# A change to a kernel

A Trainium2 kernel in Tile for eight cores. Each change is traced through the code before it is run; then its result is given, and at the end why.

## The inputs

From the reference program:

~~~python
D_MODEL = 1024
BATCH = 1
SEQ = 512
DEPTH = 2
CTX_LEN = 256
GRID_W = 64
D_MIX = D_MODEL
D_S5 = D_MIX // 2
D_LRU = D_MIX - D_S5
S5_GROUP_CH = 16
S5_GROUPS = D_S5 // S5_GROUP_CH
S5_STATE = 64
LRU_HEADS = 8
LRU_HEAD_DIM = D_LRU // LRU_HEADS
LRU_CONV = 4
LRU_PAD = (2, 1)
LRU_C = 8.0
D_FF = 2816
FFN_CONV = 3
N_DIR = 2
N_MOD = 6
LN_EPS = 1e-6
DEEPNORM_ALPHA = (2 * DEPTH) ** 0.25
DEEPNORM_BETA = (8 * DEPTH) ** -0.25
kernel_name = "hybrid_s5_rglru_convffn_deepnorm_dit"
~~~

The reference program's inputs, by name, type and shape, before any split over the cores:

~~~text
x: bfloat16 [1, 512, 1024]
c: bfloat16 [1, 1024]
ctx: bfloat16 [1, 256, 1024]
c_ctx: bfloat16 [1024]
w_mod: bfloat16 [2, 1024, 6144]
b_mod: bfloat16 [2, 6144]
w_in: bfloat16 [2, 1024, 1536]
s5_lam_re: bfloat16 [2, 2, 32, 64]
s5_lam_im: bfloat16 [2, 2, 32, 64]
s5_log_dt: bfloat16 [2, 2, 32]
s5_b_re: bfloat16 [2, 2, 32, 64, 16]
s5_b_im: bfloat16 [2, 2, 32, 64, 16]
s5_c_re: bfloat16 [2, 2, 32, 16, 64]
s5_c_im: bfloat16 [2, 2, 32, 16, 64]
s5_d: bfloat16 [2, 512]
s5_w_glu: bfloat16 [2, 512, 512]
s5_b_glu: bfloat16 [2, 512]
lru_conv_w: bfloat16 [2, 4, 512]
lru_conv_b: bfloat16 [2, 512]
lru_w_a: bfloat16 [2, 2, 8, 64, 64]
lru_b_a: bfloat16 [2, 2, 512]
lru_w_x: bfloat16 [2, 2, 8, 64, 64]
lru_b_x: bfloat16 [2, 2, 512]
lru_lam: bfloat16 [2, 2, 512]
w_out: bfloat16 [2, 1024, 1024]
ln1_g: bfloat16 [2, 1024]
ln1_b: bfloat16 [2, 1024]
ffn_w_up: bfloat16 [2, 1024, 5632]
ffn_conv_w: bfloat16 [2, 3, 3, 2816]
ffn_conv_b: bfloat16 [2, 2816]
ffn_w_down: bfloat16 [2, 2816, 1024]
ln2_g: bfloat16 [2, 1024]
ln2_b: bfloat16 [2, 1024]
~~~

## The kernel

This version passes the check below. Parts that the changes do not touch are left out, as marked.

~~~python
import math
import numpy as np
import concourse.bass as bass
from concourse import mybir
AF = mybir.ActivationFunctionType
ALU = mybir.AluOpType
f32 = mybir.dt.float32
bf = mybir.dt.bfloat16
i32 = mybir.dt.int32
MUL, ADD, SUB = ALU.mult, ALU.add, ALU.subtract
ALPHA = 4.0 ** 0.25
EPS = 1e-6
TWO_PI = 2.0 * math.pi
G8 = [list(range(8))]
NTX, NTC, NT = 64, 32, 96
# ... lines 16 to 30 left out
def kernel(tc, ins, outs):
    with tc.sbuf_pool(name="const", bufs=1) as cp, tc.sbuf_pool(name="work", bufs=1) as wp, \
            tc.psum_pool(name="ps", bufs=8) as pp:
        Kern(tc, ins, outs, cp, wp, pp).run()
class Kern:
    def __init__(self, tc, ins, outs, cp, wp, pp):
        self.tc, self.nc, self.ins, self.outs = tc, tc.nc, ins, outs
        self.cp, self.wp, self.pp = cp, wp, pp
        self.L = ins["w_in"].shape[0]
    def bank(self, shape, dt=f32, name="pb"):
        return self.pp.tile(shape, dt, name=name, tag="b")
# ... lines 42 to 48 stand in the diff
            (recv,) = cc.sems
            cc.remote_dma_broadcast_einops(out_ap, in_ap, remote_sem=recv, **kw)
            cc.wait_inc(recv, 16, acquire=[out_ap])
    def pump(self, n=10000):
        while n > 0 and self.bg:
            try:
                if next(self.bg[0]) == "tail":
                    return
                n -= 1
            except StopIteration:
                self.bg.pop(0)
    def gate(self, tile_ap, src_ap):
        self.nc.scalar.copy(tile_ap, src_ap)
    def run(self):
        E = mybir.EngineType
        with self.tc.manual_schedule(engines={E.PE, E.Activation, E.DVE, E.Pool}):
            self.body()
    def body(self):
        L = self.L
        self.bg = []
# ... lines 69 to 91 stand in the diff
            self.inproj(l, nt)
            self.mixers(l, last)
            nt2 = NTX if last else NT
            self.glu_out(l, nt2)
            self.close_stage(l, nt2, 2, "up")
            if not last:
# ... lines 98 to 100 left out
            if not last:
# ... lines 102 to 104 left out
    def zeros(self):
        nc, cp = self.nc, self.cp
        self.R1 = cp.tile([128, 8, 9, 32], bf, name="R1")
        self.R2 = cp.tile([128, 8, 9, 32], bf, name="R2")
        self.bp = cp.tile([128, 8, 32], bf, name="bpad")
        self.A1 = cp.tile([128, 4, 8, 32], bf, name="A1p")
        self.XL = cp.tile([128, 774], bf, name="XL")
# ... lines 112 to 122 stand in the diff
        self.nc.vector.tensor_copy(cols[:, 0:n], p[:])
    def load_first(self):
        nc, ins, cp, L = self.nc, self.ins, self.cp, self.L
# ... lines 126 to 133 left out
        ib = cp.tile([128, 256], bf, name="identb")
        self.identb, self.selP = ib[:, 0:128], ib[0:16, 128:256]
        rm = self.rm
        nc.sync.dma_start(out=rm[0:8, :], in_=ins["c"][0].rearrange("(k p) -> k p", p=128))
        nc.sync.dma_start(out=rm[8:16, :], in_=ins["c_ctx"][:].rearrange("(k p) -> k p", p=128))
        nc.scalar.dma_start(out=ib[:], in_=idb[:, :])
        nc.scalar.dma_start(out=rm[16:16 + 6 * L, :], in_=ins["b_mod"][:, :].rearrange("l (k p) -> (l k) p", p=128))
        wm = cp.tile([128, L, 8, 768], bf, name="wmod", tag="big2")
        self.wmod = [wm[:, l] for l in range(L)]
        self.xrow = self.wp.tile([96, 1024], bf, name="xrow", tag="PB", bufs=1)
        nc.sync.dma_start(out=self.xrow[0:64, :], in_=ins["x"][0])
        nc.sync.dma_start(out=self.xrow[64:96, :], in_=ins["ctx"][0])
        self.load_mod(0)
        self.colM = cp.tile([128, 32], f32, name="colM")
        self.rows_to_cols(rm, 32, self.colM)
        self.onesf = cp.tile([128, 96], f32, name="onesf")
        nc.vector.memset(self.onesf[:], 1.0 / 1024.0)
        self.ones_c = cp.tile([128, 1], bf, name="ones_c")
        nc.vector.memset(self.ones_c[:], 1.0 / 1024.0)
        s4 = np.zeros((4, 2, 128), np.float32)
# ... lines 154 to 160 stand in the diff
        nc.vector.memset(self.ones1[:], 1.0)
        self.junk = cp.tile([128, 1], f32, name="junk")
# ... lines 163 to 169 stand in the diff
            self.nc.sync.dma_start(out=self.wmod[l][:, k:k + 4, :], in_=src[:, k:k + 4, :])
    def load_s5(self):
        nc, ins, cp, L = self.nc, self.ins, self.cp, self.L
# ... lines 173 to 181 left out
        swt = nc.inline_tensor(sw.astype(ml_dtypes.bfloat16), name="swap_bf")
        idf = nc.inline_tensor(np.eye(128, dtype=np.float32), name="ident_f")
        self.rs = rs = cp.tile([32, 128], bf, name="rowS")
        for i, nm in enumerate(("s5_lam_re", "s5_lam_im")):
            nc.gpsimd.dma_start(out=rs[8 * L * i:8 * L * (i + 1), :].rearrange("r (h p) -> r h p", h=2),
                                in_=ins[nm][:, :, :, :].rearrange("l d g p -> (l d g) p").unsqueeze(1).to_broadcast([8 * L, 2, 64]))
        self.logdt = cp.tile([1, 8 * L], bf, name="logdt")
        nc.gpsimd.dma_start(out=self.logdt[:], in_=ins["s5_log_dt"][:, :, :].rearrange("l d g -> (l d g)").unsqueeze(0))
        self.crow = cp.tile([128, self.n_row], f32, name="crow")
# ... lines 191 to 199 stand in the diff
        nc.gpsimd.dma_start(out=A[r:r + 4 * L, :].rearrange("r (h p) -> r h p", h=2),
                            in_=ins["lru_conv_w"][:, :, :].rearrange("l j p -> (l j) p").unsqueeze(1).to_broadcast([4 * L, 2, 64]))
        r += 4 * L
        self.acol["cb"] = r
        nc.gpsimd.dma_start(out=A[r:r + L, :].rearrange("r (h p) -> r h p", h=2),
                            in_=ins["lru_conv_b"][:, :].unsqueeze(1).to_broadcast([L, 2, 64]))
        r += L
        for nm in ("lru_b_a", "lru_b_x", "lru_lam"):
            self.acol[nm] = r
            nc.gpsimd.dma_start(out=A[r:r + L, :].rearrange("l (d p) -> l d p", d=2), in_=ins[nm][:, :, :])
            r += L
        self.acol["D"] = r
        src = ins["s5_d"][:, :].rearrange("l (q p) -> (l q) p", q=2)
        nc.gpsimd.dma_start(out=A[r:r + 2 * L, :].rearrange("r (t p) -> r t p", t=4),
# ... lines 214 to 226 stand in the diff
        self.sgn = cp.tile([128, 2], f32, name="sgn")
        nc.vector.memset(self.sgn[0:64, 0:1], -1.0)
        nc.vector.memset(self.sgn[64:128, 0:1], 1.0)
        nc.vector.memset(self.sgn[0:64, 1:2], 1.0)
        nc.vector.memset(self.sgn[64:128, 1:2], -1.0)
# ... lines 232 to 235 left out
    def load_lru(self):
        nc, ins, cp, L = self.nc, self.ins, self.cp, self.L
        self.colA = cp.tile([128, 32], f32, name="colA")
# ... lines 239 to 253 stand in the diff
        for nm in ("ln1_g", "ln1_b", "ln2_g", "ln2_b"):
            nc.sync.dma_start(out=B[r:r + 8 * L, :], in_=ins[nm][:, :].rearrange("l (k p) -> (l k) p", p=128))
            r += 8 * L
        w = ins["ffn_conv_w"]
        self.bcol["fw"] = r
        for m in range(2):
            nc.sync.dma_start(out=B[r + 9 * L * m:r + 9 * L * (m + 1), :],
# ... lines 261 to 263 left out
        nc.sync.dma_start(out=B[r:r + 9 * L, 0:96], in_=w[:, :, :, 256:352].rearrange("l a b p -> (l a b) p"))
        r += 9 * L
        self.bcol["fb"] = r
        for m in range(2):
            nc.sync.dma_start(out=B[r + L * m:r + L * (m + 1), :], in_=ins["ffn_conv_b"][:, 128 * m:128 * m + 128])
        r += 2 * L
        self.bcol["fb2"] = r
        nc.sync.dma_start(out=B[r:r + L, 0:96], in_=ins["ffn_conv_b"][:, 256:352])
        self.colB = cp.tile([128, 128], f32, name="colB")
        self.rowB = B
# ... lines 274 to 278 left out
    def load_win(self, l):
        nc, cp = self.nc, self.cp
        t = cp.tile([128, 8, 256], bf, name="win", tag="win")
        src = self.ins["w_in"][l].rearrange("(k p) n -> p k n", p=128)
        for j, base in enumerate((0, 1024, 512, 512)):
            nc.sync.dma_start(out=t[:, :, 64 * j:64 * j + 64], in_=src[:, :, bass.ds(self.pid * 64 + base, 64)])
        self.win[l] = t
    def load_layer(self, l, gate):
        nc, cp, ins = self.nc, self.cp, self.ins
# ... lines 288 to 300 left out
    def load_up(self, l, gate):
        nc, cp, ins = self.nc, self.cp, self.ins
# ... lines 303 to 306 left out
        for j, base in enumerate((0, 2816)):
            nc.sync.dma_start(out=wu[:, :, 352 * j:352 * j + 352], in_=src[:, :, bass.ds(self.pid * 352 + base, 352)])
        self.wupt = wu
    def load_down(self, l, half, gate):
        nc, cp, ins = self.nc, self.cp, self.ins
        wd = cp.tile([128, 8, 3, 512], bf, name="wdown", tag=f"big{half + 1}")
        if gate is not None:
            self.gate(wd[0:1, 0, :, 0:1], gate.unsqueeze(2).to_broadcast([1, 3, 1]))
        src = ins["ffn_w_down"][l].rearrange("(r f) n -> f r n", f=352)[:, :, 512 * half:512 * half + 512]
        for m in range(3):
            mm = 128 if m < 2 else 96
            nc.sync.dma_start(out=wd[0:mm, :, m, :], in_=src[128 * m:128 * m + mm])
        self.wdown[half] = wd
    def silu(self):
        nc, cp, L = self.nc, self.cp, self.L
        th = cp.tile([128, 16], f32, name="sil_t")
# ... lines 323 to 330 left out
    def mod(self, l):
        nc, cp, L = self.nc, self.cp, self.L
        p = self.bank([128, 6, 2], f32, "pmod")
        for i in range(6):
            for k in range(8):
                nc.tensor.matmul(p[:, i, :], self.wmod[l][:, k, 128 * i:128 * i + 128], self.sil[:, k, :],
                                 start=(k == 0), stop=(k == 7))
        b = 16 + 6 * l
        nc.vector.tensor_tensor(out=self.mods[:, l, :].rearrange("p (i j) -> p i j", j=2), in0=p[:],
                                in1=self.colM[:, b:b + 6].unsqueeze(2).to_broadcast([128, 6, 2]), op=ADD)
        self.exchange(self.MOD[:, l, :].rearrange("p (r f) -> p r f", r=8), self.mods[:, l, :], repeat="R p f -> S p R f")
# ... lines 342 to 344 left out
        nc, cp, L = self.nc, self.cp, self.L
        V, n = nc.vector, 8 * L
# ... lines 347 to 352 left out
        V.tensor_tensor(out=GV[:, :, :, 1], in0=g, in1=g, op=MUL)
        V.scalar_tensor_tensor(out=GV[:, :, :, 2], in0=g, scalar=2.0, in1=GV[:, :, :, 3], op0=MUL, op1=MUL)
        V.tensor_tensor(out=GV[:, :, :, 4], in0=b, in1=b, op=MUL)
# ... lines 356 to 360 left out
        V.tensor_scalar(out=SV[:, :, 0, 1:4], in0=fl(GV[:])[:, :, 0:3], scalar1=1.0 / 1024, scalar2=None, op0=MUL)
        V.scalar_tensor_tensor(out=SV[:, :, 1, 2:4], in0=fl(GV[:])[:, :, 1:3], scalar=1.0 / 1024, in1=SV[:, :, 0, 2:4],
                               op0=MUL, op1=SUB)
# ... lines 364 to 369 left out
        V.tensor_reduce(out=self.KC[:], in_=p[:].rearrange("p n m c -> p n c m"), axis=mybir.AxisListType.X, op=ADD)
        self.AG = cp.tile([128, 2, 2, n], f32, name="AGB")
        V.tensor_scalar(out=self.AG[:], in0=ln, scalar1=ALPHA, scalar2=None, op0=MUL)
    def vectors(self, l, q):
        nc, cp, L = self.nc, self.cp, self.L
        V = nc.vector
# ... lines 376 to 378 left out
        V.tensor_scalar(out=AV[:, :, :, 2], in0=self.modv(l, q + 1), scalar1=1.0, scalar2=None, op0=ADD)
# ... lines 380 to 393 left out
        nc, cp = self.nc, self.cp
# ... lines 395 to 406 left out
    def send(self, parts, nt, rows_fn, first=None, between=None):
        cp, wp = self.cp, self.wp
        self.H = [wp.tile([128, 8, 4, nt], bf, name=f"H{h}", tag=f"H{h}", bufs=1) for h in range(2)]
        self.Rw = wp.tile([16, 8, nt], bf, name="Rw", tag="Rw", bufs=1)
        Hf = [h[:].rearrange("p r k n -> p r (k n)") for h in self.H]
        with self.tc.collective(replica_groups=G8, shared_outs=[Hf[0], Hf[1], self.Rw[:]], sems=3) as cc:
            def rows(rw):
                cc.remote_dma_broadcast_einops(self.Rw[:], rw[:], remote_sem=cc.sems[2], repeat="R p f -> S p R f")
                cc.wait_inc(cc.sems[2], 16, acquire=[self.Rw[:]])
            if first is not None:
                rows(first)
            for h in range(2):
                hs = parts(h)
                cc.remote_dma_broadcast_einops(Hf[h], hs[:].rearrange("p k n -> p (k n)"), remote_sem=cc.sems[h],
                                               repeat="R p f -> S p R f")
                cc.wait_inc(cc.sems[h], 16, acquire=[Hf[h]])
            if first is None:
                rows(rows_fn())
    def token_scales(self, nt):
        self.PB = self.wp.tile([128, 768], f32, name="PB", tag="PB", bufs=1)
        self.rhs_rows = [self.Rw[0:8, :, a:b] for j, a, b in self.segs(nt)]
        for j, a, b in self.segs(nt):
            n = 8 * (b - a)
            p = self.bank([128, n], f32, "pPB")
            self.nc.tensor.matmul(p[:].rearrange("p (r n) -> p r n", r=8), self.selP, self.Rw[:, :, a:b], start=True, stop=True)
            self.nc.scalar.copy(self.PB[:, 512 * j:512 * j + n], p[:])
    def squares(self, t, h, nt):
        nc = self.nc
        s = slice(4 * h, 4 * h + 4)
        nc.scalar.copy(self.tb[:, s, :], t[:, s, 0:nt])
        nc.scalar.activation(self.sq[:, s, :], t[:, s, 0:nt], AF.Square)
    def col1(self, nm, n=1, dt=f32):
        return self.wp.tile([96, n], dt, name=nm, tag="c_" + nm, bufs=1)
    def std(self, D, nt, out, meanwhile=None):
        V = self.nc.vector
        ve, R = self.col1("ve"), self.wp.tile([96, 1], f32, name="rstd", tag="c_rstd", bufs=4)
        V.tensor_scalar(out=ve[0:nt], in0=D, scalar1=0.0, scalar2=EPS, op0=ALU.min, op1=SUB)
# ... lines 444 to 450 left out
        V = nc.vector
# ... lines 452 to 465 left out
    def token_rows(self, nt, ln, between=None, before=None):
        nc = self.nc
        V = nc.vector
# ... lines 469 to 479 left out
        else:
            kc = self.KC[0:nt, ln, :]
            nC, w3, u, E2, nM2, D2 = (self.col1(x, n)[0:nt] for x, n in
# ... lines 483 to 496 left out
            s2 = self.col1("s2")[0:nt]
            R2 = self.std(D2, nt, s2, shifted)
# ... lines 499 to 506 left out
        V.tensor_tensor(out=be[0:nt, 9:10], in0=P, in1=be[0:nt, 8:9], op=SUB)
        if between is not None:
            between()
        pr = self.bank([16, nt], f32, "prow")
        nc.tensor.matmul(pr[:], be[0:nt, :], self.identb[0:nt, 0:nt], start=True, stop=True)
        rw = self.wp.tile([16, nt], bf, name="rows", tag="rows", bufs=1)
        V.tensor_copy(rw[:], pr[:])
        return rw
    def new_squares(self, nt):
        self.tb = self.wp.tile([128, 8, nt], bf, name="tb16", tag="w1", bufs=9)
        self.sq = self.wp.tile([128, 8, nt], bf, name="sq16", tag="sq16", bufs=1)
    def scaled(self, t, h, nt):
        nc = self.nc
        hs = self.wp.tile([128, 4, nt], bf, name="hs", tag="hs", bufs=2)
        s = slice(4 * h, 4 * h + 4)
        for j, a, b in self.segs(nt):
# ... lines 523 to 537 stand in the diff
        nc = self.nc
        s = slice(4 * h, 4 * h + 4)
        G = self.modv(l, gq)
        for j, a, b in self.segs(nt):
            nc.vector.tensor_tensor(out=t[:, s, a:b], in0=self.mix[h][:, :, a:b],
                                    in1=G[:, s, j:j + 1].to_broadcast([128, 4, b - a]), op=MUL)
        nc.vector.tensor_tensor(out=t[:, s, :], in0=t[:, s, :], in1=self.XA[:, s, 0:nt], op=ADD)
    def close_stage(self, l, nt, gq, key):
        nc = self.nc
        V = nc.vector
        n, idx = (0, l) if gq == 2 else (1, self.L + l)
        t = self.tmp([128, 8, nt], f32, "dn")
        self.new_squares(nt)
        self.warm(AF.Sqrt)
        def part(h):
            self.residual(l, nt, gq, h, t)
            hs = self.scaled(t, h, nt)
            self.squares(t, h, nt)
            return hs
        if key == "up":
            before, begin, rest = None, (lambda: self.up_begin(0, nt)), (lambda: self.up_half(1, (0, 1)))
        else:
            before, begin, rest = ((lambda: self.in_half(l + 1, 0, (0,))), (lambda: self.in_half(l + 1, 0, (1, 2, 3))),
                                   (lambda: self.in_half(l + 1, 1)))
        self.send(part, nt, lambda: self.token_rows(nt, idx, begin, before))
        rest()
        M, R = self.M_R
        loc = self.wp.tile([96, 4], bf, name="loc", tag="loc", bufs=1)[0:nt]
        nMR = self.col1("nMR")[0:nt]
        V.scalar_tensor_tensor(out=nMR, in0=M, scalar=-1.0, in1=R, op0=MUL, op1=MUL)
        V.tensor_copy(loc[:, 0:1], R)
        V.tensor_copy(loc[:, 2:3], nMR)
        V.tensor_tensor(out=loc[:, 1:2], in0=R, in1=loc[:, 0:1], op=SUB)
        V.tensor_tensor(out=loc[:, 3:4], in0=nMR, in1=loc[:, 2:3], op=SUB)
        self.token_scales(nt)
# ... lines 573 to 581 stand in the diff
            pl = self.bank([4, nt], f32, "ploc")
            nc.tensor.matmul(pl[:], loc, self.identb[0:nt, 0:nt], start=True, stop=True)
            lr = self.wp.tile([4, nt], bf, name="locr", tag="locr", bufs=1)
            V.tensor_copy(lr[:], pl[:])
            pb = self.bank([128, 2, nt], f32, "pRM")
            for c in range(2):
                nc.tensor.matmul(pb[:, c, :], self.sel4[:, c, :], lr[:], start=True, stop=True)
            rm = self.wp.tile([128, 2, nt], f32, name="rm", tag="rm", bufs=1)
            V.tensor_copy(rm[:], pb[:])
            bc = lambda c: rm[:, c:c + 1, :].to_broadcast([128, 8, nt])
            nc.gpsimd.tensor_tensor(out=t[:], in0=t[:], in1=bc(0), op=MUL)
            nc.gpsimd.tensor_tensor(out=t[:], in0=t[:], in1=bc(1), op=ADD)
        def affine():
            for k in range(8):
                o = 8 * l + k
                V.tensor_scalar(out=XA[:, k, :], in0=t[:, k, :], scalar1=self.AG[:, n, 0, o:o + 1],
                                scalar2=self.AG[:, n, 1, o:o + 1], op0=MUL, op1=ADD)
        self.broadcast = broadcast
        self.affine = affine
    def reduce_angle(self, x, n, cp, name, two=False):
        nc = self.nc
        ni = self.tmp([128, n], i32, name + "i") if n > 100 else cp.tile([128, n], i32, name=name + "i", tag=f"ri{n}", bufs=1)
        nc.vector.tensor_scalar(out=ni[:], in0=x, scalar1=1.0 / TWO_PI, scalar2=None, op0=MUL)
        c1 = float(np.float32(6.28125)) if two else float(np.float32(TWO_PI))
        c2 = TWO_PI - 6.28125
        r = self.tmp([128, n], f32, name + "r") if n > 100 else cp.tile([128, n], f32, name=name + "r", tag=f"rr{n}", bufs=2)
        nc.vector.scalar_tensor_tensor(out=r[:], in0=ni[:], scalar=-c1, in1=x, op0=MUL, op1=ADD)
        if two:
            nc.vector.scalar_tensor_tensor(out=r[:], in0=ni[:], scalar=-c2, in1=r[:], op0=MUL, op1=ADD)
        pi = float(np.nextafter(np.float32(math.pi), np.float32(0)))
        nc.vector.tensor_scalar(out=r[:], in0=r[:], scalar1=pi, scalar2=-pi, op0=ALU.min, op1=ALU.max)
        return r
    def sincos(self, r, n, s_out, c_out, name):
        nc = self.nc
        a = self.tmp([128, n], f32, name + "a")
        nc.scalar.activation(s_out, r[:], AF.Sin)
        nc.scalar.activation(a[:], r[:], AF.Abs)
        nc.scalar.activation(c_out, a[:], AF.Sin, scale=-1.0, bias=self.halfpi[:])
    def s5_common(self):
        nc, cp, wp, L = self.nc, self.cp, self.wp, self.L
        n = 8 * L
        lr = self.colS[:, 0:n]
        li = self.colS[:, n:2 * n]
        p = self.bank([128, n], f32, "pdt")
        nc.tensor.matmul(p[:], self.ones1[:], self.logdt[:], start=True, stop=True)
        T = lambda nm: cp.tile([128, n], f32, name="s5" + nm)
        V, TT = nc.vector, nc.vector.tensor_tensor
        dt, rho, th = T("dt"), T("rho"), T("th")
        nc.scalar.activation(dt[:], p[:], AF.Exp)
        TT(out=rho[:], in0=lr, in1=dt[:], op=MUL)
# ... lines 632 to 662 stand in the diff
        phr = self.reduce_angle(ph8[:], n, wp, "ph")
# ... lines 664 to 708 stand in the diff
        self.c1 = cp.tile([128, n, 16], f32, name="c1t")
        self.c2 = cp.tile([128, n, 16], f32, name="c2t")
        yield
        yield from self.s5_layer(0)
    def s5_layer(self, l):
        nc = self.nc
        V, TT = nc.vector, nc.vector.tensor_tensor
        o = slice(8 * l, 8 * l + 8)
        B1 = self.B1[:, o, :]
        pB2 = self.bank([128, 8, 16], f32, "pB2")
        nc.tensor.matmul(pB2[:].rearrange("p a b -> p (a b)"), self.swap[:], B1.rearrange("p a b -> p (a b)"), start=True, stop=True)
        bR, bI, bRs, bIs = (t[:, o].unsqueeze(2).to_broadcast([128, 8, 16]) for t in self.beta_cols)
        u, u2 = self.tmp([128, 8, 16], f32, "ub"), self.tmp([128, 8, 16], f32, "ub2")
        b1, b2 = self.b1[:, o, :], self.b2[:, o, :]
        TT(out=b1, in0=B1, in1=bR, op=MUL)
        TT(out=u[:], in0=pB2[:], in1=bIs, op=MUL)
        TT(out=b2, in0=pB2[:], in1=bRs, op=MUL)
        TT(out=u2[:], in0=B1, in1=bI, op=MUL)
        TT(out=b1, in0=b1, in1=u[:], op=ADD)
        TT(out=b2, in0=b2, in1=u2[:], op=SUB)
        yield
        for v, dst in ((0, self.c1), (1, self.c2)):
            pc = self.bank([128, 128], f32, "pc")
            for i in range(2):
                nc.tensor.matmul(pc[64 * i:64 * i + 64, :], self.crows[:, l, i if v == 0 else 1 - i, :], self.identb[:],
                                 start=True, stop=True, skip_group_check=True)
            sc = self.sgn[:, 1:2] if v == 0 else -1.0
            nc.scalar.activation(dst[:, o, :].rearrange("p a b -> p (a b)"), pc[:], AF.Copy if v else AF.Identity, scale=sc)
        yield
    def s5_prep(self, l):
        nc, cp, wp = self.nc, self.cp, self.wp
        o = 8 * l
        R1, R2, bp = self.R1, self.R2, self.bp
        def grp(t3, g2):
            return t3.rearrange("p (a b) c -> p a b c", b=2)[:, :, g2]
        def cmul(eng, dst, a, n, ne, eo, g2, x, y, op):
# ... lines 745 to 752 stand in the diff
            return lambda: eng.tensor_tensor(out=out, in0=ta[:], in1=tb[:], op=op)
        def series(todo):
# ... lines 755 to 765 stand in the diff
        SIN = cp.tile([128, 2, 4, 97], f32, name="SIN", tag="SIN")
        A8 = cp.tile([128, 2, 4, 97], f32, name="A8", tag="A8")
        ang = self.tmp([128, 776], f32, "angk")
        def angles():
            for d in range(2):
                oo = o + 4 * d
                nc.vector.tensor_tensor(out=ang[:, 388 * d:388 * d + 388].rearrange("p (g q) -> p g q", g=4),
                                        in0=self.phi[:, oo:oo + 4].unsqueeze(2).to_broadcast([128, 4, 97]),
                                        in1=self.kidx[:, d, :].unsqueeze(1).to_broadcast([128, 4, 97]), op=MUL)
                nc.gpsimd.tensor_copy(A8[:, d], self.r8[:, oo:oo + 4].unsqueeze(2).to_broadcast([128, 4, 97]))
                yield
            nc.gpsimd.memset(A8[:, 0, :, 0:1], 0.0)
            nc.gpsimd.memset(A8[:, 1, :, 96:97], 0.0)
            r = self.reduce_angle(ang[:], 776, wp, "rk")
            yield
            fl = lambda t: t[:].rearrange("p d g q -> p (d g q)")
            self.sincos(r, 776, fl(SIN), fl(COS), "rk")
            yield
        LS1 = cp.tile([128, 8, 2, 128], bf, name="LS1", tag="LS1")
        LS2 = cp.tile([128, 8, 2, 128], bf, name="LS2", tag="LS2")
        A1 = self.A1
# ... lines 787 to 800 left out
        TO = cp.tile([128, 2, 2, 256], bf, name="TO", tag="TO")
        self.s5 = dict(LS1=LS1, LS2=LS2, R1=R1, R2=R2, TO=TO, COS=COS, SIN=SIN, A8=A8)
        def response(pr_):
            p = self.bank([128, 2, 256], f32, "pto")
            for tau in range(8):
                hp, t4 = tau // 4, tau % 4
                first = True
                for d in range(2):
                    for g2 in range(2):
# ... lines 810 to 816 left out
                        nc.tensor.matmul(out, bp[:, dg, :], rhs.rearrange("p a b -> p (a b)"),
                                         start=(first and hp == 0), stop=True, skip_group_check=True)
                        first = False
            D = self.acol["D"] + 2 * l + pr_
            for hp in range(2):
                for h in range(2):
                    src = p[:, hp, 128 * h:128 * h + 128]
                    dst = TO[:, pr_, hp, 128 * h:128 * h + 128]
                    if h == hp:
                        nc.vector.scalar_tensor_tensor(out=dst, in0=self.identf[:], scalar=self.colA[:, D:D + 1],
                                                       in1=src, op0=MUL, op1=ADD)
                    else:
                        nc.scalar.copy(dst, src)
        def blocks():
            for g2 in range(2):
                nc.vector.tensor_copy(grp(bp[:], g2)[:, :, 16 * g2:16 * g2 + 16], grp(self.b1[:, o:o + 8, :], g2))
        if l == 0:
            for _ in r_products(nc.gpsimd, R2, self.c2, self.c1, SUB):
                pass
            yield from a_products(0)
            state_weights(0)
# ... lines 838 to 847 stand in the diff
            blocks()
            yield from r_products(nc.vector, R1, self.c1, self.c2, ADD)
            yield from r_products(nc.vector, R2, self.c2, self.c1, SUB)
            yield from a_products(0)
            yield "tail"
            state_weights(0)
            yield from a_products(1)
# ... lines 855 to 857 left out
            yield from angles()
    def lru_common(self):
        nc, cp, L = self.nc, self.cp, self.L
        self.rows_to_cols(self.rowL, 32, self.colA)
        a = self.acol
        lam = self.colA[:, a["lru_lam"]:a["lru_lam"] + L]
        T = lambda nm: cp.tile([128, L], f32, name="lru" + nm)
        na, e, ln, rl, sp = T("na"), T("e"), T("ln"), T("rl"), T("sp")
        nc.vector.scalar_tensor_tensor(out=na[:], in0=lam, scalar=-1.0, in1=lam, op0=MUL, op1=ALU.min)
        nc.scalar.activation(e[:], na[:], AF.Exp)
        nc.scalar.activation(ln[:], e[:], AF.Ln, bias=self.one_c[:])
        nc.vector.tensor_scalar(out=rl[:], in0=lam, scalar1=-1.0, scalar2=0.0, op0=MUL, op1=ALU.max)
        nc.vector.tensor_tensor(out=sp[:], in0=rl[:], in1=ln[:], op=ADD)
        self.sp4, self.sm4, self.hba, self.hbx = T("sp4"), T("sm4"), T("hba"), T("hbx")
        nc.vector.tensor_scalar(out=self.sp4[:], in0=sp[:], scalar1=4.0, scalar2=None, op0=MUL)
        nc.vector.tensor_scalar(out=self.sm4[:], in0=sp[:], scalar1=-4.0, scalar2=None, op0=MUL)
        for dst, nm in ((self.hba, "lru_b_a"), (self.hbx, "lru_b_x")):
            nc.vector.tensor_scalar(out=dst[:], in0=self.colA[:, a[nm]:a[nm] + L], scalar1=0.5, scalar2=None, op0=MUL)
# ... lines 876 to 883 stand in the diff
        self.fb = []
        for m in range(3):
            for t in range(9):
                c = b["fw"] + 9 * L * m + l * 9 + t if m < 2 else b["fw2"] + l * 9 + t
                nc.vector.tensor_scalar(out=self.fd[:, t, m, :], in0=self.identb[:], scalar1=self.colB[:, c:c + 1],
# ... lines 889 to 891 left out
    def x_in(self):
        nc = self.nc
        p = self.bank([128, 8, 96], bf, "pxt")
        for k in range(8):
            nc.tensor.transpose(p[:, k, :], self.xrow[:, 128 * k:128 * k + 128], self.identb[0:96, 0:96])
        self.x0 = self.tmp([128, 8, 96], bf, "x0")
        nc.vector.tensor_copy(self.x0[:], p[:])
        self.XA = self.wp.tile([128, 8, 96], f32, name="XA", tag="XA", bufs=2)
        def affine():
            nc.gpsimd.tensor_scalar(out=self.XA[:], in0=self.x0[:], scalar1=ALPHA, scalar2=None, op0=MUL)
        self.affine, self.broadcast = affine, None
    def in_half(self, l, h, pieces=(0, 1, 2, 3)):
        nc, W = self.nc, self.win[l]
        if h == 0 and 0 in pieces:
            self.pin = [[self.bank([128, 512], f32, f"px{m}"), self.bank([128, 256], f32, f"pc{m}")] for m in range(2)]
        for i, (m, (j, a, b)) in enumerate((m, seg) for m in (1, 0) for seg in self.segs(NT)):
            if i in pieces:
                o = self.pin[m][j][:].rearrange("p (r n) -> p r n", r=8)
                for k in range(4):
                    nc.tensor.matmul(o, W[:, 4 * h + k, 128 * m:128 * m + 128], self.H[h][:, :, k, a:b],
                                     start=(h == 0 and k == 0), stop=False, skip_group_check=True)
# ... lines 913 to 921 stand in the diff
                nc.tensor.matmul(ps[m][j][:].rearrange("p (r n) -> p r n", r=8), wj[:, 128 * m:128 * m + 128], self.rhs_rows[j],
                                 start=False, stop=True, skip_group_check=True)
        XL, PB = self.XL, self.PB
        self.ug = self.tmp([128, 768], bf, "ug")
        V = nc.vector
        self.warm(AF.Exp)
        V.tensor_tensor(out=XL[:, 261:773], in0=ps[1][0][:], in1=PB[:, 0:512], op=MUL)
        V.tensor_tensor(out=XL[:, 2:258], in0=ps[1][1][:], in1=PB[:, 512:768], op=MUL)
        V.tensor_tensor(out=self.ug[:, 256:768], in0=ps[0][0][:], in1=PB[:, 0:512], op=MUL)
        V.tensor_tensor(out=self.ug[:, 0:256], in0=ps[0][1][:], in1=PB[:, 512:768], op=MUL)
        if l + 1 < self.L:
            self.load_win(l + 1)
# ... lines 934 to 940 stand in the diff
        pxc = self.bank([128, 512], f32, "xcx")
        pcc = self.bank([128, 256], f32, "xcc")
        for p, a, n in ((pxc, 259, 512), (pcc, 0, 256)):
            for j in range(4):
                PE.matmul(p[:], self.cdiag[:, 4 * l + j, :], XL[:, a + j:a + j + n], start=(j == 0), stop=(j == 3))
        U = self.wp.tile([128, 2, 192], bf, name="U", tag="U")
# ... lines 947 to 949 left out
        XC = tmp([128, 768], bf, "XC")
        cb = self.colA[:, self.acol["cb"] + l:self.acol["cb"] + l + 1]
        for p, a, b in ((pxc, 256, 768), (pcc, 0, 256)):
            ACT.activation(XC[0:64, a:b], p[0:64, :], AF.Identity, bias=cb[0:64])
            ACT.activation(XC[64:128, a:b][:, ::-1], p[64:128, :], AF.Identity, bias=cb[64:128])
        mz = self.wp.tile([128, 3, 4, 97], f32, name="mz", tag="mz", bufs=1)
        Z = [mz[:, 0], mz[:, 1]]
        IX = [mz[:, 2], tmp([128, 4, 97], f32, "IX1", tag="IX1", bufs=1)[:]]
        G.memset(Z[0][:, :, 0:1], 0.0)
        G.memset(Z[1][:, :, 96:97], 0.0)
        CG = tmp([128, 2, 4, 97], bf, "CG")
        SG = tmp([128, 2, 4, 97], bf, "SG")
        def states(d):
            ps = []
            for v, LS in ((0, s5["LS1"]), (1, s5["LS2"])):
                p = self.bank([128, 4, 96], f32, f"s{v}")
                for g in range(4):
                    segs = ((0, 192, 0),) if d == 0 else ((64, 192, 0), (0, 64, 64))
                    for a, b, o in segs:
                        n = (b - a) // 2
                        for h in range(2):
                            PE.matmul(p[:, g, o:o + n], LS[:, d * 4 + g, h, :], U[:, g // 2, a + h:b:2],
# ... lines 972 to 974 left out
            z2 = tmp([128, 4, 96], f32, "z2", tag="w1", bufs=9)
            V.tensor_tensor(out=Z[d][:, :, zs], in0=ps[0][:], in1=COS[:, d, :, zs], op=MUL)
            V.tensor_tensor(out=z2[:], in0=ps[1][:], in1=SIN[:, d, :, zs], op=MUL)
            G.tensor_tensor(out=Z[d][:, :, zs], in0=Z[d][:, :, zs], in1=z2[:], op=ADD)
        def gates(Wt, dst, hb):
            for a, n in ((256, 512), (0, 256)):
                pg = self.bank([128, n], f32, "pg")
                PE.matmul(pg[:], Wt[:, l, :], XC[:, a:a + n], start=True, stop=True)
# ... lines 983 to 993 stand in the diff
        ACT.activation(av[:], thr[:], AF.Exp, scale=sm, bias=sm)
        ACT.activation(a2[:], av[:], AF.Square)
        ACT.activation(tq[:], thr[:], AF.Tanh, scale=sp, bias=sp)
        V.scalar_tensor_tensor(out=thi[:], in0=thi[:], scalar=1.0, in1=XC[:], op0=ADD, op1=MUL)
        fl = lambda t: t.rearrange("p g q -> p (g q)")
        V.tensor_tensor_scan(fl(IX[0]), fl(A8[:, 0]), fl(Z[0]), 0.0, MUL, ADD)
        G.tensor_tensor(out=CG[:, 0], in0=IX[0], in1=COS[:, 0], op=MUL)
        V.tensor_tensor(out=SG[:, 0], in0=IX[0], in1=SIN[:, 0], op=MUL)
        V.tensor_tensor_scan(fl(IX[1])[:, ::-1], fl(A8[:, 1])[:, ::-1], fl(Z[1])[:, ::-1], 0.0, MUL, ADD)
        G.tensor_tensor(out=CG[:, 1], in0=IX[1], in1=COS[:, 1], op=MUL)
        V.scalar_tensor_tensor(out=a2[:], in0=a2[:], scalar=1.0, in1=tq[:], op0=ADD, op1=MUL)
        V.tensor_tensor(out=SG[:, 1], in0=IX[1], in1=SIN[:, 1], op=MUL)
        self.pump()
        if self.broadcast is not None:
            self.broadcast()
        ACT.activation(tq[:], a2[:], AF.Sqrt, scale=0.25)
# ... lines 1010 to 1016 stand in the diff
        HS = tmp([128, 768], bf, "HS")
        V.tensor_tensor_scan(HS[:], av[:], thi[:], 0.0, MUL, ADD)
        py = self.bank([128, 2, 2, 96], f32, "py")
        for pr in range(2):
            for h in range(2):
# ... lines 1022 to 1024 left out
                for d in range(2):
                    for R, X in ((s5["R2"], SG), (s5["R1"], CG)):
# ... lines 1027 to 1035 left out
                for i, (w, x, a, b) in enumerate(mm):
                    PE.matmul(py[:, pr, h, a:b], w, x, start=(i == 0), stop=(i == len(mm) - 1), skip_group_check=True)
# ... lines 1038 to 1044 left out
        nt = NTX if last else NT
# ... lines 1046 to 1050 left out
        V.tensor_tensor(out=Y[64:128, :, 0:NTX], in0=hv(HL, 256, 768), in1=hv(gg, 256, 768), op=MUL)
# ... lines 1052 to 1065 left out
    def glu_out(self, l, nt):
        nc = self.nc
        Yr = self.Yr
        th = self.tmp([64, 8, nt], bf, "thg")
# ... lines 1070 to 1116 left out
    def ffn(self, l, nt):
# ... lines 1118 to 1121 left out
        PB, V = self.PB, nc.vector
# ... lines 1123 to 1168 left out
        self.ar = self.wp.tile([128, 8, 3 * 96], bf, name="actr", tag="actr")
# ... lines 1170 to 1175 left out
    def down(self, l, nt):
        nc = self.nc
        A = self.ar[:].rearrange("p r (m n) -> p r m n", m=3)
# ... lines 1179 to 1191 left out
        nc, l, nt = self.nc, self.L - 1, NTX
        V = nc.vector
        rows = self.cp.tile([64, 2, 1024], bf, name="gbrow", tag="wup")
        for i, nm in enumerate(("ln2_g", "ln2_b")):
# ... lines 1196 to 1210 left out
        V.scalar_tensor_tensor(out=D[:, 0:1], in0=S[:, 0:1], scalar=S[:, 0:1], in1=S[:, 4:5], op0=MUL, op1=SUB)
# ... lines 1212 to 1214 left out
        V.scalar_tensor_tensor(out=nMR, in0=S[:, 0:1], scalar=-1.0, in1=R, op0=MUL, op1=MUL)
# ... lines 1216 to 1230 left out
~~~

## The check

Each version is built for the chip and then run in the instruction-level simulator with its race detector on. The run must end, and the outputs must be finite and agree with the reference within bounds. A version can fail by a data race, a semaphore race, a deadlock, NaN or inf, wrong values, a read of memory that it has not written, or a refusal by the build. The simulator fills memory that was never written with NaN and refuses most reads of bytes that still belong to an earlier tile. Tile gives a tile its slot at its first write; tiles of one tag take their slots in the order in which the code first writes them, while other ready work may be reordered; a deadlock over slots is found when the kernel is built. The race detector takes semaphore waits and drains, with what follows from them, as order. Queue order serves between TensorE's matmuls and transposes, except in the row-tile case below; on another engine it does not order a compute instruction's write after an earlier compute instruction's read, whatever the distance. It also counts as data races, when nothing orders them, two engines on one PSUM bank and 32-partition quadrant, reads included; two matmuls from different row tiles of one tiling mode into one bank and quadrant; and two Pool instructions in which different Q7 cores both read or both write the same 16 partitions, the cores being counted from each operand's start partition. A wait on an engine's compute instruction covers its earlier compute instructions. Most reads of SBUF or PSUM bytes last written under another tensor's name are refused, padding included.

## Change 1, to the kernel above

~~~diff
--- before.py
+++ after.py
@@ -42,7 +42,7 @@
     def tmp(self, shape, dt=f32, name="tmp", tag=None, bufs=None):
         if tag is None:
             n = int(np.prod(shape[1:]))
-            tag, bufs = ("w3", 5) if dt in (f32, i32) else ("w1", 9)
+            tag, bufs = ("w3", 4) if dt in (f32, i32) and n > 384 else ("w1", 9)
         return self.wp.tile(shape, dt, name=name, tag=tag, bufs=bufs)
     def exchange(self, out_ap, in_ap, **kw):
         with self.tc.collective(replica_groups=G8, shared_outs=[out_ap], sems=1) as cc:
@@ -69,23 +69,33 @@
         self.zeros()
         self.load_first()
         self.load_s5()
+        self.load_win(0)
         self.load_lru()
         self.silu()
+        nc = self.nc
+        nc.gpsimd.memset(self.R2[:], 0.0)
+        nc.gpsimd.memset(self.R1[:], 0.0)
         self.rows_to_cols(self.rs, 16 * L, self.colS)
         self.bg = [self.s5_common(), self.s5_prep(0)]
+        self.pump(3)
+        self.x_in()
+        self.pump(4)
+        self.mod(0)
+        nc.gpsimd.memset(self.XL[:], 0.0)
         self.pump(2)
-        self.x_in()
-        self.pump(2)
-        rw = self.open_rows(NT)
-        self.pump(2)
-        self.mod(0)
-        self.pump(1)
+        self.new_squares(NT)
+        for h in range(2):
+            self.squares(self.x0, h, NT)
         self.vectors(0, 0)
-        self.open_stage(NT, rw)
+        self.open_stage(NT)
         self.pump()
         self.corrections("in", 0)
+        self.token_scales(NT)
         self.load_late()
         self.lru_common()
+        self.in_half(0, 0)
+        self.in_half(0, 1)
+        self.pump()
         nt = NT
         for l in range(L):
             last = l == L - 1
@@ -112,11 +122,9 @@
         self.up = cp.tile([128, 3, 10, 66], bf, name="upad")
         self.upc = cp.tile([128, 3, 258], bf, name="upadc")
         self.rm = cp.tile([32, 128], bf, name="rowM")
-        nc.vector.memset(self.rm[:], 0.0)
-        for t in (self.A1[:].rearrange("p a b c -> p (a b c)"), self.R1[:].rearrange("p a b c -> p (a b c)"),
-                  self.R2[:].rearrange("p a b c -> p (a b c)"), self.bp[:].rearrange("p a b -> p (a b)"), self.XL[:],
-                  self.up[:].rearrange("p a b c -> p (a b c)"), self.upc[:].rearrange("p a b -> p (a b)")):
-            nc.vector.memset(t.bitcast(f32), 0.0)
+        self.rowL = cp.tile([32, 128], bf, name="rowL")
+        for t in (self.rm, self.rowL, self.A1, self.bp):
+            nc.vector.memset(t[:], 0.0)
     def rows_to_cols(self, rows, n, cols):
         p = self.bank([128, n], bf, "ptr")
         self.nc.tensor.transpose(p[:], rows[0:n, :], self.identb[0:n, 0:n])
@@ -154,7 +162,7 @@
         s4[0:2, 0], s4[2:4, 1] = 1.0, 1.0
         s4t = nc.inline_tensor(s4.reshape(4, 256).astype(b16), name="sel4_bf")
         self.sel4 = cp.tile([4, 2, 128], bf, name="sel4")
-        nc.sync.dma_start(out=self.sel4[:].rearrange("p a b -> p (a b)"), in_=s4t[:, :])
+        self.s4t = s4t
         self.beta = cp.tile([96, 16], bf, name="beta")
         nc.vector.memset(self.beta[:], 0.0)
         self.ones1 = cp.tile([1, 128], bf, name="ones1")
@@ -163,7 +171,6 @@
         self.half1 = cp.tile([1, 96], bf, name="half1")
         nc.vector.memset(self.half1[:], 0.5)
         self.win, self.wup, self.wdown = {}, {}, {}
-        self.load_win(0)
     def load_mod(self, l):
         src = self.ins["w_mod"][l].rearrange("(k p) n -> p k n", p=128)
         for k in range(0, 8, 4):
@@ -191,9 +198,7 @@
         nc.gpsimd.dma_start(out=self.crow[:], in_=cr[0, :].partition_broadcast(128))
         self.kidx = self.crow[:, 0:194].rearrange("p (d q) -> p d q", d=2)
         self.eidx = self.crow[:, 194:228].rearrange("p (d q) -> p d q", d=2)
-        A = cp.tile([32, 128], bf, name="rowL")
-        nc.vector.memset(A[:], 0.0)
-        self.rowL = A
+        A = self.rowL
         self.acol = {}
         r = 0
         self.acol["cw"] = r
@@ -214,13 +219,13 @@
                             in_=src.unsqueeze(1).to_broadcast([2 * L, 4, 32]))
         r += 2 * L
         self.swap = cp.tile([128, 128], bf, name="swap")
-        nc.gpsimd.dma_start(out=self.swap[:], in_=swt[:, :])
+        nc.sync.dma_start(out=self.swap[:], in_=swt[:, :])
         self.B1 = cp.tile([128, 8 * L, 16], bf, name="B1")
         for i, nm in enumerate(("s5_b_re", "s5_b_im")):
-            nc.gpsimd.dma_start(out=self.B1[64 * i:64 * i + 64], in_=ins[nm][:, :, :, :, :].rearrange("l d g p c -> p (l d g) c"))
+            nc.sync.dma_start(out=self.B1[64 * i:64 * i + 64], in_=ins[nm][:, :, :, :, :].rearrange("l d g p c -> p (l d g) c"))
         self.crows = cp.tile([128, L, 2, 64], bf, name="crows")
         for i, nm in enumerate(("s5_c_re", "s5_c_im")):
-            nc.gpsimd.dma_start(out=self.crows[:, :, i, :], in_=ins[nm][:, :, :, :, :].rearrange("l d g c p -> (d g c) l p"))
+            nc.sync.dma_start(out=self.crows[:, :, i, :], in_=ins[nm][:, :, :, :, :].rearrange("l d g c p -> (d g c) l p"))
         self.identf = cp.tile([128, 128], f32, name="identf")
         nc.gpsimd.dma_start(out=self.identf[:], in_=idf[:, :])
         self.colS = cp.tile([128, 32], f32, name="colS")
@@ -239,15 +244,16 @@
         self.WA = cp.tile([128, L, 128], bf, name="WA")
         self.WX = cp.tile([128, L, 128], bf, name="WX")
         for t, nm in ((self.WA, "lru_w_a"), (self.WX, "lru_w_x")):
-            nc.vector.memset(t[:], 0.0)
+            nc.gpsimd.memset(t[:], 0.0)
             for d in range(2):
                 nc.sync.dma_start(out=t[64 * d:64 * d + 64, :, 64 * d:64 * d + 64],
                                   in_=ins[nm][:, d, 0, :, :].rearrange("l i j -> i l j"))
     def load_late(self):
         nc, ins, cp, L = self.nc, self.ins, self.cp, self.L
         gate = self.PB[0:1, 0:1]
+        nc.sync.dma_start(out=self.sel4[:].rearrange("p a b -> p (a b)"), in_=self.s4t[:, :])
         B = cp.tile([128, 128], bf, name="rowB")
-        nc.gpsimd.memset(B[:], 0.0)
+        nc.vector.memset(B[:], 0.0)
         self.gate(B[0:1, 0:1], gate)
         r = 0
         self.bcol = {"ln": 0}
@@ -523,15 +529,8 @@
             nc.vector.tensor_tensor(out=hs[:, :, a:b], in0=t[:, s, a:b],
                                     in1=self.Af[:, s, j:j + 1].to_broadcast([128, 4, b - a]), op=MUL)
         return hs
-    def open_rows(self, nt):
-        self.new_squares(nt)
-        for h in range(2):
-            self.squares(self.x0, h, nt)
-        return self.token_rows(nt, None)
-    def open_stage(self, nt, rw):
-        self.send(lambda h: self.scaled(self.x0, h, nt), nt, None, first=rw)
-        self.token_scales(nt)
-        self.in_begin = None
+    def open_stage(self, nt):
+        self.send(lambda h: self.scaled(self.x0, h, nt), nt, lambda: self.token_rows(nt, None))
     def warm(self, func):
         self.nc.scalar.activation(self.junk[:], self.one_c[:], func)
     def residual(self, l, nt, gq, h, t):
@@ -573,9 +572,9 @@
         gate = self.PB[0:1, 0:1]
         if key == "up":
             self.load_down(l, 0, gate)
+            self.load_down(l, 1, gate)
         else:
             self.load_layer(l + 1, gate)
-            self.load_down(l + 1, 1, gate)
         XA = self.wp.tile([128, 8, nt], f32, name="XA", tag="XA", bufs=2)
         self.XA = XA
         def broadcast():
@@ -632,31 +631,38 @@
         TT(out=th[:], in0=li, in1=dt[:], op=MUL)
         yield
         E1, Th, em1 = T("E1"), T("Th"), T("em1")
-        nc.scalar.activation(E1[:], rho[:], AF.Exp)
-        nc.scalar.activation(Th[:], rho[:], AF.Tanh, scale=0.5)
-        V.scalar_tensor_tensor(out=em1[:], in0=E1[:], scalar=1.0, in1=Th[:], op0=ADD, op1=MUL)
-        yield
-        self.rho = rho
-        thr = self.reduce_angle(th[:], n, wp, "tha", two=True)
-        self.thr = T("thr")
-        V.tensor_copy(self.thr[:], thr[:])
-        yield
         self.PR = cp.tile([128, n, 17], f32, name="PR")
         self.PI = cp.tile([128, n, 17], f32, name="PI")
         mag = self.tmp([128, n * 17], f32, "mag")
         ang = self.tmp([128, n * 17], f32, "ang")
         rm = self.tmp([128, n * 17], f32, "rm")
-        for l in range(L):
-            for d in range(2):
-                o = (l * 2 + d) * 4
-                ex = self.eidx[:, d, :].unsqueeze(1).to_broadcast([128, 4, 17])
-                TT(out=ang[:, o * 17:(o + 4) * 17].rearrange("p (g e) -> p g e", g=4),
-                   in0=self.thr[:, o:o + 4].unsqueeze(2).to_broadcast([128, 4, 17]), in1=ex, op=MUL)
-                TT(out=rm[:, o * 17:(o + 4) * 17].rearrange("p (g e) -> p g e", g=4),
-                   in0=rho[:, o:o + 4].unsqueeze(2).to_broadcast([128, 4, 17]), in1=ex, op=MUL)
+        def powers(dst, base):
+            TT(out=dst[:].rearrange("p (l d g e) -> p l d g e", l=L, d=2, g=4)[:, :, d],
+               in0=base[:].rearrange("p (l d g) -> p l d g", l=L, d=2)[:, :, d].unsqueeze(3).to_broadcast([128, L, 4, 17]),
+               in1=self.eidx[:, d, :].unsqueeze(1).unsqueeze(1).to_broadcast([128, L, 4, 17]), op=MUL)
+        self.rho = rho
+        nc.scalar.activation(E1[:], rho[:], AF.Exp)
+        nc.scalar.activation(Th[:], rho[:], AF.Tanh, scale=0.5)
+        for d in range(2):
+            powers(rm, rho)
         nc.scalar.activation(mag[:], rm[:], AF.Exp)
         self.r8 = T("r8")
         nc.scalar.activation(self.r8[:], rho[:], AF.Exp, scale=8.0)
+        yield
+        thr = self.reduce_angle(th[:], n, wp, "tha", two=True)
+        self.thr = T("thr")
+        V.tensor_copy(self.thr[:], thr[:])
+        s2, sth = T("s2"), T("sth")
+        nc.scalar.activation(s2[:], self.thr[:], AF.Sin, scale=0.5)
+        nc.scalar.activation(sth[:], self.thr[:], AF.Sin)
+        V.scalar_tensor_tensor(out=em1[:], in0=E1[:], scalar=1.0, in1=Th[:], op0=ADD, op1=MUL)
+        yield
+        for d in range(2):
+            powers(ang, self.thr)
+        ar = self.reduce_angle(ang[:], n * 17, wp, "an")
+        sn = self.tmp([128, n * 17], f32, "sn17")
+        cs = self.tmp([128, n * 17], f32, "cs17")
+        self.sincos(ar, n * 17, sn[:], cs[:], "an")
         yield
         ph8 = T("ph8")
         V.tensor_scalar(out=ph8[:], in0=self.thr[:], scalar1=8.0, scalar2=None, op0=MUL)
@@ -664,45 +670,34 @@
         self.phi = T("phi")
         V.tensor_copy(self.phi[:], phr[:])
         yield
-        ar = self.reduce_angle(ang[:], n * 17, wp, "an")
+        q, a_r, a_i = T("q"), T("a_r"), T("a_i")
+        m2, m3 = T("m2"), T("m3")
+        TT(out=q[:], in0=s2[:], in1=s2[:], op=MUL)
+        TT(out=m2[:], in0=lr, in1=lr, op=MUL)
+        TT(out=m3[:], in0=li, in1=li, op=MUL)
+        TT(out=q[:], in0=q[:], in1=E1[:], op=MUL)
+        TT(out=m2[:], in0=m2[:], in1=m3[:], op=ADD)
+        TT(out=a_i[:], in0=E1[:], in1=sth[:], op=MUL)
+        V.scalar_tensor_tensor(out=a_r[:], in0=q[:], scalar=-2.0, in1=em1[:], op0=MUL, op1=ADD)
+        rec = T("rec")
+        V.reciprocal(rec[:], m2[:])
         yield
-        s2, sth = T("s2"), T("sth")
-        nc.scalar.activation(s2[:], self.thr[:], AF.Sin, scale=0.5)
-        nc.scalar.activation(sth[:], self.thr[:], AF.Sin)
-        sn = self.tmp([128, n * 17], f32, "sn17")
-        cs = self.tmp([128, n * 17], f32, "cs17")
-        self.sincos(ar, n * 17, sn[:], cs[:], "an")
+        bR, bI, t1, t2 = T("bR"), T("bI"), T("t1"), T("t2")
+        sg = self.sgn[:, 0:1]
+        bIs, bRs = T("bIs"), T("bRs")
+        TT(out=bR[:], in0=a_r[:], in1=lr, op=MUL)
+        TT(out=t1[:], in0=a_i[:], in1=li, op=MUL)
+        TT(out=bI[:], in0=a_i[:], in1=lr, op=MUL)
+        TT(out=t2[:], in0=a_r[:], in1=li, op=MUL)
+        TT(out=bR[:], in0=bR[:], in1=t1[:], op=ADD)
+        TT(out=bI[:], in0=bI[:], in1=t2[:], op=SUB)
+        TT(out=bR[:], in0=bR[:], in1=rec[:], op=MUL)
+        TT(out=bI[:], in0=bI[:], in1=rec[:], op=MUL)
+        V.tensor_scalar(out=bRs[:], in0=bR[:], scalar1=sg, scalar2=None, op0=MUL)
+        V.tensor_scalar(out=bIs[:], in0=bI[:], scalar1=sg, scalar2=None, op0=MUL)
         flat = lambda t: t[:].rearrange("p a b -> p (a b)")
         TT(out=flat(self.PR), in0=mag[:], in1=cs[:], op=MUL)
         TT(out=flat(self.PI), in0=mag[:], in1=sn[:], op=MUL)
-        yield
-        q, a_r, a_i = T("q"), T("a_r"), T("a_i")
-        TT(out=q[:], in0=s2[:], in1=s2[:], op=MUL)
-        TT(out=q[:], in0=q[:], in1=E1[:], op=MUL)
-        V.scalar_tensor_tensor(out=a_r[:], in0=q[:], scalar=-2.0, in1=em1[:], op0=MUL, op1=ADD)
-        yield
-        TT(out=a_i[:], in0=E1[:], in1=sth[:], op=MUL)
-        m2, m3 = T("m2"), T("m3")
-        TT(out=m2[:], in0=lr, in1=lr, op=MUL)
-        TT(out=m3[:], in0=li, in1=li, op=MUL)
-        TT(out=m2[:], in0=m2[:], in1=m3[:], op=ADD)
-        rec = T("rec")
-        V.reciprocal(rec[:], m2[:])
-        yield
-        bR, bI, t1 = T("bR"), T("bI"), T("t1")
-        TT(out=bR[:], in0=a_r[:], in1=lr, op=MUL)
-        TT(out=t1[:], in0=a_i[:], in1=li, op=MUL)
-        TT(out=bR[:], in0=bR[:], in1=t1[:], op=ADD)
-        TT(out=bR[:], in0=bR[:], in1=rec[:], op=MUL)
-        TT(out=bI[:], in0=a_i[:], in1=lr, op=MUL)
-        TT(out=t1[:], in0=a_r[:], in1=li, op=MUL)
-        TT(out=bI[:], in0=bI[:], in1=t1[:], op=SUB)
-        TT(out=bI[:], in0=bI[:], in1=rec[:], op=MUL)
-        yield
-        sg = self.sgn[:, 0:1]
-        bIs, bRs = T("bIs"), T("bRs")
-        V.tensor_scalar(out=bIs[:], in0=bI[:], scalar1=sg, scalar2=None, op0=MUL)
-        V.tensor_scalar(out=bRs[:], in0=bR[:], scalar1=sg, scalar2=None, op0=MUL)
         self.beta_cols = bR, bI, bRs, bIs
         self.b1 = cp.tile([128, n, 16], f32, name="b1t")
         self.b2 = cp.tile([128, n, 16], f32, name="b2t")
@@ -745,8 +740,9 @@
             pick = lambda t: grp(t[:, o + a:o + a + n], g2)
             P = lambda t: pick(t)[:, :, eo:eo + ne].unsqueeze(3).to_broadcast([128, n // 2, ne, 16])
             Q = lambda t: pick(t).unsqueeze(2).to_broadcast([128, n // 2, ne, 16])
-            ta = self.tmp([128, n // 2, ne, 16], f32, "ta", tag="w1", bufs=9)
-            tb = self.tmp([128, n // 2, ne, 16], f32, "tb", tag="w1", bufs=9)
+            tag, bufs = ("cm", 2) if eng is nc.gpsimd else ("w1", 9)
+            ta = self.tmp([128, n // 2, ne, 16], f32, "ta", tag=tag, bufs=bufs)
+            tb = self.tmp([128, n // 2, ne, 16], f32, "tb", tag=tag, bufs=bufs)
             eng.tensor_tensor(out=ta[:], in0=P(self.PR), in1=Q(x), op=MUL)
             eng.tensor_tensor(out=tb[:], in0=P(self.PI), in1=Q(y), op=MUL)
             out = dst.rearrange("p (a b) e c -> p a b e c", b=2)[:, :, g2, :, 16 * g2:16 * g2 + 16]
@@ -755,11 +751,15 @@
             last = None
             for args in todo:
                 add = cmul(*args)
+                if args[0] is nc.gpsimd:
+                    add()
+                    add = None
                 if last is not None:
                     last()
                 last = add
                 yield
-            last()
+            if last is not None:
+                last()
         def r_products(eng, R, x, y, op):
             return series([(eng, R[:, a:a + 4], a, 4, 9, 8, g2, x, y, op) for g2 in range(2) for a in (0, 4)])
         COS = cp.tile([128, 2, 4, 97], f32, name="COS", tag="COS")
@@ -838,10 +838,10 @@
             yield from angles()
             yield from a_products(1)
             state_weights(1)
+            blocks()
+            for _ in r_products(nc.gpsimd, R1, self.c1, self.c2, ADD):
+                pass
             yield "tail"
-            blocks()
-            yield from r_products(nc.vector, R1, self.c1, self.c2, ADD)
-            yield
             response(0)
             response(1)
         else:
@@ -876,8 +876,7 @@
         self.cdiag = cp.tile([128, 4 * L, 128], bf, name="cdiag")
         for q in range(4 * L):
             c = a["cw"] + q
-            nc.vector.tensor_scalar(out=self.cdiag[:, q, :], in0=self.identb[:], scalar1=self.colA[:, c:c + 1],
-                                    scalar2=None, op0=MUL)
+            nc.scalar.activation(self.cdiag[:, q, :], self.identb[:], AF.Identity, scale=self.colA[:, c:c + 1])
     def ffn_prep(self, l):
         nc, cp, b, L = self.nc, self.cp, self.bcol, self.L
         self.fd = cp.tile([128, 9, 3, 128], bf, name="fdiag", tag="fdiag")
@@ -913,9 +912,6 @@
     def inproj(self, l, nt):
         nc = self.nc
         wj = self.wj
-        if l == 0:
-            self.in_half(l, 0)
-            self.in_half(l, 1)
         ps = self.pin
         for m in (1, 0):
             for j, a, b in self.segs(NT):
@@ -934,7 +930,7 @@
     def mixers(self, l, last):
         nc = self.nc
         ug, XL = self.ug, self.XL
-        V, ACT, G, PE = nc.vector, nc.scalar, nc.gpsimd, nc.tensor
+        V, ACT, G, PE = nc.vector, nc.scalar, nc.gpsimd if l else nc.vector, nc.tensor
         s5 = self.s5
         COS, SIN, A8 = s5["COS"], s5["SIN"], s5["A8"]
         tmp = self.tmp
@@ -983,11 +979,9 @@
                 ACT.activation(dst[:, a:a + n], pg[:], AF.Tanh, scale=0.5, bias=hb[:, l:l + 1])
         thr, thi = tmp([128, 768], f32, "thr"), tmp([128, 768], bf, "thi")
         states(0)
-        self.pump(2)
         gates(self.WA, thr, self.hba)
         gates(self.WX, thi, self.hbx)
         states(1)
-        self.pump(2)
         av, tq = tmp([128, 768], f32, "av"), tmp([128, 768], bf, "tq")
         a2 = tmp([128, 768], bf, "a2")
         sp, sm = self.sp4[:, l:l + 1], self.sm4[:, l:l + 1]
@@ -1010,7 +1004,6 @@
         if l == 0:
             for k in range(1, self.L):
                 self.mod(k)
-                self.load_down(0, 1, None)
             self.ln_consts()
         self.vectors(l, 3)
         V.tensor_tensor(out=thi[:], in0=thi[:], in1=tq[:], op=MUL)
~~~

### Trace

1. The diff in order.
 - `tmp`: f32/i32 tiles over 384 elements go to tag "w3" with 4 buffers (was 5). Smaller ones go to "w1" with 9.
 - `body`: `load_win(0)` moves, Pool memsets of `R2`, `R1` and `XL` are added, and the `pump`, `x_in`, `mod`, `token_scales` and `in_half` calls are reordered.
 - `zeros`: the loop that zeroed `A1, R1, R2, bp, XL, up, upc` now runs over `(self.rm, self.rowL, self.A1, self.bp)`.
 - `sel4`'s DMA moves to `load_late`. `rowL` is created in `zeros`. `swap`, `B1` and `crows` load from SP.
 - The memsets of `WA`, `WX` and `rowB` change engine.
 - `open_rows` is merged into `open_stage`, and `load_down(l, 1, gate)` moves to the "up" stage.
 - `s5_common` is reordered. Pool `cmul` uses a new tag "cm" with 2 buffers, and `R1` is built on Pool before the tail.
 - `cdiag` is built on ScalarE, `G` is VectorE in layer 0, and some pumps in `mixers` go.

2. Do the smaller f32 tiles fit "w1"? The limit is 384 * 4 = 1536 bytes, the size of a [128,768] bf16 tile and of `tb16` (8*96*2 = 1536), so the slot does not grow. In `s5_common`, n = 16 and n*17 = 272. The "w1" writes run `rm`, `mag`, then `x0`, `ang`, `ani`, `anr`, `sn17`, `ana`, `cs17`: nine tiles at most. `u` and `u2` come next; `rm` ended at `mag`'s Exp, and `mag` and `cs17` end at the `PR`/`PI` products, all issued before `u`. `x0` lives on until `affine`, but slots come from a free pool, so it only holds one of nine. This closes.

3. Does "w3" with 4 slots deadlock in `angles`? The tiles are `ang` (776), the integer `rki`, `rkr` and `rka`. The first two end at the write of `rkr`, before `rka`. The peak is 3. In `mixers`, `thr` and `av` plus one `dn` make 3. Whether a left-out f32 tile over 384 elements adds to this is not printed. The printed uses fit.

4. Is `powers` right in shape? `dst` viewed as "p l d g e" and cut at d gives [128, 2, 4, 17]. `base` cut the same way and unsqueezed broadcasts to that shape, and `eidx[:, d, :]` unsqueezed twice does too. The flat index is ((l*2+d)*4+g)*17+e, the removed loop's offset `o*17` with o = (l*2+d)*4. The first trip d=0 and the last d=1 cover both halves before `mag` reads `rm` and before `reduce_angle` reads `ang`.

5. Are the SP loads legal? The Trainium skill's DMA page ties casts to GpSimd's queue. `swt` is bfloat16 into bf16 `swap`. `lru_w_a` and `w_in` already load from SP into bf16 tiles, so the inputs are evidently bf16, and `B1` and `crows` need no cast.

6. Does "cm" with two slots stall? On Pool, `ta` and `tb` are written, and `add()` is called at once because `args[0] is nc.gpsimd`. Each pair is therefore consumed before the next pair's first write. Four trips of `r_products` reuse the two slots. `last` stays None, and `if last is not None` guards the end.

7. Who zeroes `R1` and `R2` before the block products? `nc.gpsimd.memset(self.R2[:], 0.0)` and its `R1` twin stand in `body` before `self.bg` exists, so both precede the products. `XL` is memset after `mod(0)` and before `inproj` writes columns 2:258 and 261:773, which leaves the pads zero. `rm`, `rowL`, `A1` and `bp` stay in the new `zeros` loop.

8. `load_down(l, 1, gate)` uses "big2", which `wmod` held. In layer 0 the loop `self.mod(k)` runs in `mixers`, so `wmod`'s last reader precedes the "up" stage. In layer 1 the earlier holder ended at `down(0)`. The half is loaded before `down` in each layer. This closes.

9. `send` with `first=None` sends both halves and then `rows(rows_fn())`. `vectors(0, 0)` precedes it for `Af`, and `new_squares` and `squares` precede `token_rows`. `token_scales` writes `PB` before `load_late` takes its gate. `corrections` now runs before `PB` exists; its body is left out. `sel4` is first read in `broadcast`, which is None in layer 0's `mixers`, so its later load is in time.

10. PSUM: `in_half(0, 0)` takes four banks of eight for `pin`. The following `pump()` runs `response(0)` and `response(1)`, one bank each, and these are evacuated by VectorE and ScalarE. Four banks remain for those, so no stall. `cdiag` by `AF.Identity` with a [128,1] f32 scale is a legal ACTIVATE.

11. What remains from the old loop is `up` and `upc`. They are allocated by `self.up = cp.tile([128, 3, 10, 66], bf, name="upad")` and `self.upc = cp.tile([128, 3, 258], bf, name="upadc")`. The old lines `self.up[:].rearrange(...)`, `self.upc[:].rearrange(...)` with `nc.vector.memset(t.bitcast(f32), 0.0)` wrote every byte. The new loop omits both, and no added line of the diff writes either.

12. Is their border read? A row block of 10 by 66 frames 8 by 64 = 512 grid tokens with one element on every side, and 258 frames 256 context tokens. `ffn_prep` builds nine diagonal taps per channel block (`for t in range(9)`), so a 3x3 convolution by matmul reads shifted windows that take in the frame. Row 0, row 9, columns 0 and 65, and `upc` columns 0 and 257 depended on the memset. The third channel block has 96 channels, so its partitions 96 to 127 depended on it too if read. The FFN lines that fill and read the tiles are left out, but a second zeroing there would have made the removed one redundant, and nothing printed shows one.

13. Weighing: the slot, bank and operand questions close on the printed lines. The lost zeroing of `up` and `upc` holds on every schedule. It would be met at the first FFN convolution of layer 0, when the taps take in border bytes that no instruction has written. Those bytes hold the simulator's NaN fill, so the forecast is a read of never-written memory, with NaN in the outputs as the alternative form of the same fault. The remaining doubt is a left-out line that zeroes the frame.

Verdict before the run: it reads memory that it has not written, or goes out of bounds (chance of passing: 17 in 100).

### Result

The version read memory that it had not written, or went out of bounds.

~~~text
concourse.bass_interp.WorkerFailure: Worker process crashed during simulation: 1 (exit code 1), 2 (exit code 1), 3 (exit code 1), 4 (exit code 1), 5 (exit code 1), 6 (exit code 1), 7 (exit code 1), 8 (exit code 1)
Worker 1 raised RuntimeError: Attempt to read data for sbuf tensor upad_110 (id: 11) accessed memory that's partially uninitialized
(The other workers' errors are in this exception's `raised`, and on stderr.)
~~~

## Trying a fix

Steps 11 and 12 found this fault. `upad_110` in worker 1's message is `self.up`, the tile named "upad", whose zeroing the new loop drops; its frame stays unwritten. `self.upc` lost its zeroing with it, so a repair must fill both.

~~~diff
--- before.py
+++ after.py
@@ -83,4 +83,6 @@
         self.mod(0)
         nc.gpsimd.memset(self.XL[:], 0.0)
+        nc.gpsimd.memset(self.up[:], 0.0)
+        nc.gpsimd.memset(self.upc[:], 0.0)
         self.pump(2)
         self.new_squares(NT)
~~~

Both tiles are then written whole, 1980 and 774 elements per partition, before any layer runs, and Tile makes later writes of their interiors and reads of their frames wait for the Pool memsets. No tile or slot is added, and the early VectorE work stays as the change left it. The remaining risk is a second fault in the reordered stages or left-out FFN lines, which the stop at `upad_110` would have hidden. Chance of passing: 86 in 100.

The patched version passed the check.

The run confirms that with both memsets the kernel passes on the simulator; the patched version was not run on a chip. It cures the fault, since the frames hold real zeros. No run tested the `upc` line alone. The patch gives up none of the change, though Pool fills the tiles ahead of its later `s5_prep` work. The loop in `zeros` could take them instead, on VectorE as before the change.

## Why change 1 failed

The rule that decides the case, that most reads of never-written bytes are refused, comes from the check. Before the change, the loop in `zeros` ended with `nc.vector.memset(t.bitcast(f32), 0.0)`, which wrote every byte of both padded tiles, so later fills needed to cover only part of them. A chip would be harmed too: the convolution's padding would be whatever earlier data SBUF held (not run).

The trace in hindsight. The forecast was right. Step 11 decided it, by setting the old memset loop against the new one and finding no other writer; step 12 tied the frame to the taps. Step 7 is false where it says "before `self.bg` exists": `body` sets `self.bg = []` at its start, and the memsets only precede the line that puts the generators in it. The order that the step needs still holds. Step 12's case for the read rested on left-out FFN lines, as it said; the result settles that no left-out line zeroes all of `up` before that read. For `upc` the message is silent, and the patched version zeroes it as well, so no run shows what its line alone does. Step 3 left unprinted "w3" tiles open; the patched version keeps that tag and passes the build.

To carry over. When an initialising loop over several padded tiles is split up or moved, list every tile of the old loop and find its new writer before the first read that takes in the padding.
